# A change to a kernel

A Trainium2 kernel in Tile. Each change is traced through the code before it is run; then its result is given, and at the end why.

## The inputs

From the reference program:

~~~python
D_MODEL = 1024
BATCH = 1
SEQ = 1024
DEPTH = 1
CHUNK = 64
Q_BLOCK = 128
EPS = 1e-6
NEG_BIG = -1e30
EXP_CLIP = 60.0
D_MIX = D_MODEL
N_MIXERS = 4
GROUP_W = D_MIX // N_MIXERS
S5_CH = 16
S5_GROUPS = GROUP_W // S5_CH
S5_STATE = 64
S5_DT_MIN = 1e-3
S5_DT_MAX = 1e-1
HG_HEADS = 4
HG_DH = GROUP_W // HG_HEADS
FOX_HEADS = 4
FOX_DH = GROUP_W // FOX_HEADS
ML_HEADS = 4
ML_DH = GROUP_W // ML_HEADS
ML_CONV = 4
D_FF = int(math.ceil(8 * D_MODEL / 3 / 256)) * 256
COL_WIDTHS = (GROUP_W,) * 8 + (FOX_HEADS,) + (GROUP_W,) * 4 + (ML_HEADS, ML_HEADS)
D_IN = sum(COL_WIDTHS)
SPLIT_IDX = tuple(int(c) for c in np.cumsum(COL_WIDTHS)[:-1])
F32 = jnp.float32
HEAD_DIM = 64
NSA_HEADS = 8
NSA_KV_HEADS = 2
NSA_GROUP = NSA_HEADS // NSA_KV_HEADS
SWA_HEADS = 8
SWA_KV_HEADS = 2
SWA_GROUP = SWA_HEADS // SWA_KV_HEADS
NSA_WIDTH = NSA_HEADS * HEAD_DIM
SWA_WIDTH = SWA_HEADS * HEAD_DIM
NSA_KV_WIDTH = NSA_KV_HEADS * HEAD_DIM
SWA_KV_WIDTH = SWA_KV_HEADS * HEAD_DIM
def setup_inputs(seed=0):
    out = dict(first_inputs(seed))
    for name, value in second_inputs(seed + 1).items():
        if name != "x":
            out[name + "_2"] = value
    return out
def setup_inputs(seed=0):
    import zlib
    import numpy as np
    out = dict(_drawn_inputs(seed))
    spreads = {}
    factors = {'s5_lambda_re': 200.0,
     'ln_ffn_post': 2.883,
     'norm_mix_g_2': 4.737,
     'cmp_pos_k_2': 8.0,
     'cmp_pos_v_2': 3.692,
     'norm_ffn_g_2': 2.892,
     'b_group_2': 4.493,
     'b_expert_2': 5.617,
     'norm_final_g_2': 22.858,
     'sinks_2': 54.188}
    for name, (base, spread) in spreads.items():
        noise = np.random.default_rng([zlib.crc32(name.encode()), seed]).standard_normal(out[name].shape)
        drawn = base * np.exp(spread * noise) if base else spread * noise
        out[name] = jnp.asarray(drawn.astype(out[name].dtype))
    for name, factor in factors.items():
        out[name] = (out[name] * factor).astype(out[name].dtype)
    return out
~~~

## The kernel

This version passes the check below. Parts that the changes do not touch are left out, as marked.

~~~python
import math
from functools import partial
from contextlib import ExitStack, nullcontext
import concourse.bass as bass
import concourse.tile as tile
from concourse import mybir
from concourse._compat import with_exitstack
from concourse.masks import make_identity
F32 = mybir.dt.float32
FR = mybir.dt.float32r
BF = mybir.dt.bfloat16
I32 = mybir.dt.int32
# ... lines 13 to 17 left out
P = 128
T = 1024
D = 1024
KT = D // P
NT = T // P
DFF = 2816
NEG = -1e30
EPS = 1e-6
HD = 64
def dap(t, offset, dims):
    return bass.AP(tensor=t.tensor, offset=t.offset + offset, ap=dims)
class Kern:
    def __init__(self, ctx, tc, ins, out, dbg=None):
# ... lines 31 to 41 left out
        nc.vector.tensor_scalar(yi, x.bitcast(I32), 1, None, op0=ALU.logical_shift_right)
        nc.vector.tensor_scalar(yi, yi, -1.0, 1597463007.0, op0=ALU.mult, op1=ALU.add)
        a = pool.tile([p, n], F32, tag=f"rsq_a{n}", name="rsq_a")
        for _ in range(3):
# ... lines 46 to 49 left out
    def mean_rstd(self, pool, ss, n, width, eps=EPS):
        ms = pool.tile([ss.shape[0], n], F32, tag=f"ms{n}", name="ms")
        self.nc.vector.tensor_scalar(ms, ss, 1.0 / width, eps, op0=ALU.mult, op1=ALU.add)
        return self.rsqrt(pool, ms, n)
    def split(self, raw, hi, lo, eng=None, after=None):
# ... lines 55 to 57 left out
    def split_ps(self, ps, hi, lo, scale=1.0):
        self.nc.scalar.activation(hi, ps, AF.Copy, scale=scale)
        self.nc.vector.scalar_tensor_tensor(lo, ps, scale, hi.bitcast(F32), op0=ALU.mult, op1=ALU.subtract)
    def load_w(self, pool, src, c0, n, kt=KT, tag="w", width=None, eng=None, raw_bufs=None, ring=None):
# ... lines 62 to 64 left out
        hi = (ring or pool).tile([P, kt, width], FR, tag=tag + "h", name=tag + "h")
# ... lines 66 to 76 left out
    def norm_T(self, pool, psum, load_tile, gain0, hi, lo, sq_tile, col0=0, tiles=range(NT), keep=None):
        nc = self.nc
        tiles = list(tiles)
        for h0 in range(0, len(tiles), 4):
            grp = tiles[h0:h0 + 4]
            xs, ss = [], pool.tile([P, 4], F32, tag="n_ss", name="n_ss")
# ... lines 83 to 145 left out
    def gemm_w(self, src, c0, n=P):
        return self.load_w(self.ws, src, c0, n, width=P, raw_bufs=self.raws, ring=self.wring)
    def gemm_fm(self, src, c0, consume, n=P, w=None, halves=range(2)):
# ... lines 149 to 154 left out
    def gemm_tm(self, src, c0, n, consume, halves=range(2)):
# ... lines 156 to 163 left out
        self.gemm_fm(src, c0, flip, n, halves=halves)
    def block1a(self, x, ymix):
        nc, tc, i = self.nc, self.tc, self.i
        with ExitStack() as st:
# ... lines 168 to 182 left out
            with ExitStack() as gem, ExitStack() as s5:
# ... lines 184 to 190 left out
                with ExitStack() as t_:
                    tmp = pool("n_tmp", stack=t_)
                    def load(t):
                        xt = tmp.tile([P, D], F32, tag="x", name="xt", bufs=8)
                        nc.sync.dma_start(xt, x[t * P:(t + 1) * P, :])
                        return xt
                    self.norm_T(self.sm, self.pst, load, 0, *a, lambda: tmp.tile([P, D], F32, tag="sq", name="n_sq"))
# ... lines 198 to 254 left out
    def s5_prep(self, tmp):
        nc, i, sm, mx = self.nc, self.i, tmp, self.s5p
        V, G = nc.vector, nc.gpsimd
# ... lines 258 to 266 left out
        M, A, S = ALU.mult, ALU.add, ALU.subtract
# ... lines 268 to 336 left out
        for c in range(2):
# ... lines 338 to 340 left out
            for b in range(2):
                src = ps[64 * b:64 * b + 64].rearrange("n h (t g p) -> n h t g p", g=2, p=16)[:, :, :, b, :]
# ... lines 343 to 379 left out
    def s5_main(self, mx):
        nc, sm = self.nc, mx
        V = nc.vector
        M, A = ALU.mult, ALU.add
# ... lines 384 to 433 left out
        ss = sm.tile([P, 8], F32, name="s5ss")
# ... lines 435 to 451 left out
        V, G = nc.vector, nc.gpsimd
        M, A, S = ALU.mult, ALU.add, ALU.subtract
# ... lines 454 to 478 left out
        V.tensor_scalar(lb, lb, 0.0, None, op0=ALU.max)
# ... lines 480 to 585 left out
    def head_norm(self, sm, src, dst):
        nc = self.nc
        ss = sm.tile([P, 4], F32, tag="hn_ss", name="hn_ss", bufs=2)
        sq = sm.tile([P, 4, HD], F32, tag="u3", name="hn_sq", bufs=2)
# ... lines 590 to 596 left out
        nc.scalar.activation(t1, t1, AF.Exp, scale=-1.0)
        nc.scalar.activation(t1, t1, AF.Ln, bias=1.0)
        nc.vector.scalar_tensor_tensor(dst, src, 0.0, t1, op0=ALU.min, op1=ALU.subtract)
    def ml_prep(self, sm, mx):
        nc = self.nc
        V, G = nc.vector, nc.gpsimd
        M, A, S = ALU.mult, ALU.add, ALU.subtract
        qk = self.mqk = [sm.tile([P, 2, T], F32, name=f"mqk{j}") for j in range(2)]
        for j in range(4):
            src, dst = mx.tile([P, T], F32, tag="raw", name="mraw", bufs=2), qk[j // 2][:, j % 2]
# ... lines 607 to 614 left out
        V.tensor_scalar(qk[0], qk[0], 0.5, None, op0=M)
# ... lines 616 to 634 left out
        nc.scalar.activation(fl, fl, AF.Exp, scale=-1.0)
# ... lines 636 to 662 left out
    def ml_chunk(self, sm, c):
        nc = self.nc
        V, G = nc.vector, nc.gpsimd
        M, A, S = ALU.mult, ALU.add, ALU.subtract
# ... lines 667 to 691 left out
        E = sm.tile([P, 4, P], F32, tag="mE", name="mE", bufs=2)
# ... lines 693 to 720 left out
        nc.scalar.activation(og, og, AF.Tanh, scale=0.5)
        V.tensor_scalar(og, og, 0.5, 0.5, op0=M, op1=A)
# ... lines 723 to 727 left out
        V, G = nc.vector, nc.gpsimd
        M, A, S = ALU.mult, ALU.add, ALU.subtract
# ... lines 730 to 744 left out
    def fox_tile(self, t):
        nc, at = self.nc, self.att
        V = nc.vector
        M, S = ALU.mult, ALU.subtract
# ... lines 749 to 751 left out
        Q = at.tile([P, 4, P], FR, tag="Q", name="f_Q", bufs=2)
# ... lines 753 to 756 left out
        nc.scalar.activation(Q, qr, AF.Copy, scale=0.125)
# ... lines 758 to 773 left out
    def bcast(self, pool, src, name, eng=None):
# ... lines 775 to 777 left out
    def mix_ffn(self, x, ymix, hmid, h1):
        nc, tc, i = self.nc, self.tc, self.i
        V, G = nc.vector, nc.gpsimd
        NF = DFF // P
        M, A, S = ALU.mult, ALU.add, ALU.subtract
        with ExitStack() as st:
# ... lines 784 to 841 left out
            def normed(xs):
                n = len(xs)
                ss = wk.tile([P, n], F32, tag=f"n_ss{n}", name="n_ss")
# ... lines 845 to 888 left out
            for g in range(2):
                for t in range(4 * g, 4 * g + 4):
                    xt = xtile()
# ... lines 892 to 897 left out
                    ss = wk.tile([P, 2, 1], F32, tag="o_ss", name="o_ss")
# ... lines 899 to 905 left out
            for half in range(2):
                hh = []
                for f in range(NF // 2):
# ... lines 909 to 931 left out
                    def add(ps, u, name):
# ... lines 933 to 942 left out
                    for m in range(2):
                        E = G if f else V
# ... lines 945 to 958 left out
                def following(B):
# ... lines 960 to 963 left out
                    xs = []
# ... lines 965 to 974 left out
                ss = [wk.tile([P, 2, 2], F32, tag="p_ss", name="p_ss") for _ in range(2)]
# ... lines 976 to 1014 left out
    def block2a(self, gT, oab, qd, mo):
        nc, tc, i = self.nc, self.tc, self.i
        with ExitStack() as st, ExitStack() as dead:
# ... lines 1018 to 1039 left out
            with tc.high_priority(offset=200):
                first = {c0: self.gemm_w(i["w_in_2"], c0) for c0 in (512, 640)}
            a = [half.tile([P, KT, 512], FR, name="a1_" + c) for c in ("hi", "lo")]
            self.a_half[1] = [[b[:, k] for b in a] for k in range(KT)]
            with tc.tile_pool(name="b_tmp", bufs=1, reuse_waits="tile") as tmp:
# ... lines 1045 to 1080 left out
    def v_tile(self, nm):
        return self.xs.tile([P, NT, P], F32, tag="x", name="v_" + nm)
# ... lines 1083 to 1108 left out
    def q_gemm(self, c0, kind, slopes):
        nc = self.nc
        for c in range(4):
            g = c // 2
            def consume(h, ps, c=c, g=g):
                Q = self.att.tile([P, 2, 512], FR, tag="Qs", name="Qs", bufs=2)
                for b in range(2):
                    sc = 0.125 / slopes[2 * c + b]
                    src = ps[64 * b:64 * b + 64]
                    hi, lo = Q[64 * g:64 * g + 64, b], Q[64 - 64 * g:128 - 64 * g, b]
                    nc.scalar.activation(hi, src, AF.Copy, scale=sc)
                    nc.vector.scalar_tensor_tensor(lo, src, sc, hi.bitcast(F32), op0=ALU.mult, op1=ALU.subtract)
# ... lines 1121 to 1124 left out
    def q_load(self, kind, g, t):
        Q = self.att.tile([P, 4, P], FR, tag="Q", name="Q")
        self.nc.sync.dma_start(Q.bitcast(F32), self.qd[kind, g, t])
        return Q
    def quad(self, scores, n, bias, scale, vfn, sink=None):
        nc = self.nc
        V = nc.vector
# ... lines 1132 to 1137 left out
        for h0 in range(0, 4, gh):
            sb = at.tile([P, T], F32, tag="at_sb", name="at_sb")
            if n <= 512:
                sps = self.pss.tile([P, 512], F32, tag="s", name="at_s")
            for j in range(min(gh, 4)):
                hd = h0 + j
                mm = []
                for c0 in range(0, n, 512):
# ... lines 1146 to 1151 left out
                    V.tensor_tensor_reduce(out=sb[:, j * n + c0:j * n + c1], in0=sp, in1=bias(hd)[:, c0:c1], scale=scale(hd),
                                           scalar=-3e38, op0=ALU.add, op1=ALU.max, accum_out=mm[-1])
# ... lines 1154 to 1160 left out
                nc.scalar.activation(p, p, AF.Exp, bias=m[:, hd:hd + 1], accum_out=z[:, hd:hd + 1])
            w = min(gh, 4) * n
            pT = at.tile([P, T], F32, tag="at_pT", name="at_pT", bufs=2)
# ... lines 1164 to 1175 left out
        if sink is not None:
            zs = at.tile([P, 4], F32, tag="at_zs", name="at_zs")
            V.tensor_tensor(zs, sink, m, ALU.add)
            nc.scalar.activation(zs, zs, AF.Exp)
            V.tensor_tensor(z, z, zs, ALU.add)
        V.reciprocal(z, z)
        return o, z
    def att_consts(self, sm):
        nc = self.nc
        G = nc.gpsimd
        self.dist = sm.tile([P, T + P], F32, name="dist")
        self.dwin = sm.tile([P, 384], F32, name="dwin")
        self.dswa = sm.tile([P, 256], F32, name="dswa")
        for t, n in ((self.dist, T + P), (self.dwin, 384), (self.dswa, 256)):
# ... lines 1190 to 1197 left out
        G.iota(self.dcmp, pattern=[[-P, NT], [16, 64]], base=31, channel_multiplier=0,
               allow_small_or_imprecise_dtypes=True)
        G.affine_select(out=self.dcmp, in_=self.dcmp, pattern=[[P, NT], [-16, 64]], compare_op=ALU.is_ge, fill=NEG,
                        base=-31, channel_multiplier=1)
        self.mcmp0 = sm.tile([P, 64], F32, name="mcmp0")
        G.memset(self.mcmp0, 1.0)
        G.affine_select(out=self.mcmp0, in_=self.mcmp0, pattern=[[-16, 64]], compare_op=ALU.is_ge, fill=0.0,
                        base=-31, channel_multiplier=1)
# ... lines 1206 to 1218 left out
        self.blk = sm.tile([16, T], BF, name="blk")
        G.memset(self.blk, NEG)
        v = self.blk.rearrange("j (b k) -> j b k", k=64)
        G.affine_select(out=v, in_=v, pattern=[[1, 16], [0, 64]], compare_op=ALU.is_equal, fill=0.0,
                        base=0, channel_multiplier=-1)
# ... lines 1224 to 1226 left out
    def sinks(self, sm):
# ... lines 1228 to 1232 left out
        for h in range(8):
            nc.vector.scalar_tensor_tensor(self.snk[:, h:h + 1], pos, 2.0 ** (-8.0 * (h + 1) / 16), self.snk[:, h:h + 1],
                                           op0=ALU.mult, op1=ALU.add)
    def compress(self, tmp, first):
        nc, sm, i = self.nc, self.sm, self.i
        V = nc.vector
# ... lines 1239 to 1251 left out
        for half in range(2):
            for kp, c0 in zip(kps, first):
                def consume(h, ps, kp=kp):
                    for g in range(2):
                        for d in range(2):
                            dst = kp[64 * d:64 * d + 64, g, 256 * h:256 * h + 256]
                            src = ps[64 * g:64 * g + 64].rearrange("p (m d) -> p m d", d=2)[:, :, d]
                            if (g + d) % 2:
                                V.tensor_copy(dst, src)
                            else:
                                nc.scalar.copy(dst, src)
                self.gemm_fm(i["w_in_2"], c0, consume, w=first[c0] if half == 0 else None, halves=[half])
        for kind, kp in zip("kv", kps):
            w1 = [tmp.tile([P, 16, P], F32, tag="w1", name="w1" + kind, bufs=3) for _ in range(2)]
            for m in range(2):
                nc.sync.dma_start(w1[m], i["cmp_w1_" + kind + "_2"][:, m * P:(m + 1) * P].rearrange("(l p) f -> p l f", p=P))
            w2 = tmp.tile([P, 2, 64], F32, tag="w2c", name="w2c", bufs=2)
            nc.sync.dma_start(w2, i["cmp_w2_" + kind + "_2"].rearrange("(m p) d -> p m d", p=P))
            hid = tmp.tile([P, 2, 2, 64], F32, tag="cp", name="hid", bufs=2)
            for m in range(2):
# ... lines 1272 to 1277 left out
                V.tensor_scalar(hid[:, m], ps[:, :, 0:64], pb, None, op0=ALU.add)
                th = tmp.tile([P, 2, 64], F32, tag="cpT", name="cth", bufs=2)
                nc.scalar.activation(th, hid[:, m], AF.Tanh, scale=0.5)
                V.scalar_tensor_tensor(hid[:, m], th, 1.0, hid[:, m], op0=ALU.add, op1=ALU.mult)
            ps = self.pst.tile([P, 2, 64], F32, tag="t", name="c2_ps")
            if kind == "k":
                for m in range(2):
                    nc.tensor.matmul(ps[0:64], w2[:, m], hid[:, m], start=(m == 0), stop=(m == 1))
                for g in range(2):
                    for d in range(2):
                        nc.scalar.activation(self.kcA[64 * d:64 * d + 64, g], ps[0:64, g], AF.Copy, scale=0.5)
# ... lines 1289 to 1291 left out
            else:
                for g in range(2):
                    for d in range(2):
                        for m in range(2):
                            nc.tensor.matmul(ps[64 * d:64 * d + 64, g], hid[:, m, g], w2[:, m],
                                             start=(m == 0), stop=(m == 1))
                nc.scalar.activation(self.vc, ps, AF.Copy, scale=0.5)
# ... lines 1299 to 1303 left out
    def swa(self, g, t, kv, slopes):
        nc = self.nc
        (kA, kL), v = kv
        Q = self.q_load(0, g, t)
# ... lines 1308 to 1315 left out
    def nsa(self, g, t, slc, win, slopes):
        nc, sm, at = self.nc, self.sm, self.att
        V = nc.vector
        M, A, S = ALU.mult, ALU.add, ALU.subtract
# ... lines 1320 to 1322 left out
        Q = self.q_load(1, g, t)
# ... lines 1324 to 1362 left out
        for br in range(2):
# ... lines 1364 to 1367 left out
            else:
                o, rz = self.quad(scores, (t + 1) * P, lambda hd: self.dist[:, T - t * P:], lambda hd: slopes[4 * g + hd],
# ... lines 1370 to 1375 left out
    def select(self, p, t4):
        nc, sm = self.nc, self.sm
        V = nc.vector
        pc = sm.tile([P, 68], F32, tag="pc", name="pc", bufs=2)
        V.memset(pc[:, 0:1], 0.0)
        V.tensor_reduce(pc[:, 1:65], p.rearrange("t h c -> t c h"), AX.X, ALU.add)
# ... lines 1382 to 1384 left out
        V.tensor_reduce(r3, pv[:, :, 0:3], AX.X, ALU.add)
        V.tensor_tensor(imp, pv[:, :, 3], pc[:, 0:64].rearrange("t (j c) -> t j c", c=4)[:, :, 0], ALU.add)
        V.scalar_tensor_tensor(imp, imp, 0.5, r3, op0=ALU.mult, op1=ALU.add)
        V.tensor_tensor(imp, imp, self.sfree[:, t4], ALU.mult)
        V.tensor_tensor(imp, imp, self.sfix[:, t4], ALU.add)
# ... lines 1390 to 1399 left out
    def o_pair(self, j, name):
        return [self.op.tile([P, 4, T], FR, tag=f"{c}{j}", name=f"{name}{c}{j}") for c in "hl"]
    def attended(self, oab):
        ot = [self.o_pair(j, "o") for j in range(2)]
        for g in range(2):
            ys = [self.xs.tile([P, D], F32, tag="x", name="ot") for _ in range(4)]
            for t, y in enumerate(ys):
                self.nc.sync.dma_start(y, oab[(4 * g + t) * P:(4 * g + t + 1) * P])
            for k in range(KT):
                ps = self.pst.tile([P, 512], F32, tag="t", name="n_ps")
                for j, y in enumerate(ys):
# ... lines 1411 to 1413 left out
    def block2b(self, h1, gT, ot, x2d, xnd, rp):
        nc, tc, i = self.nc, self.tc, self.i
        V = nc.vector
        M, A, S = ALU.mult, ALU.add, ALU.subtract
        self.route_consts(rp)
        self.pm = rp.tile([P, 2, NT], F32, name="posm")
        with ExitStack() as st:
            pool = lambda name, bufs=1, **k: st.enter_context(
                tc.tile_pool(name=name, bufs=bufs, reuse_waits="tile", **k))
            slot = self.eslot
            wk = pool("m_wk", 2)
            big = pool("m_big")
            xp = pool("m_x", 2)
# ... lines 1427 to 1430 left out
            mix = [[slot([P, 4, 512], F32, "mix") for _ in range(2)] for _ in range(2)]
            wo = []
            for j, n in enumerate(("w_a_2", "w_b_2")):
                for f in range(KT):
                    early = j == 0 and f < 2
                    if f % 4 == 0 or j == 0 and f == 2:
                        f0, nf = f, 2 if j == 0 and f < 4 else 4
                        raw = xp.tile([P, 4, 256], F32, tag="x", name="wab_r") if early else slot([P, 4, P * nf], F32, "wab_r")
# ... lines 1439 to 1446 left out
                    if early:
                        gts, g0 = (xp if f == 0 else wk).tile([P, 1, T], F32, tag="x" if f == 0 else "xT", name="gt", bufs=2 - f), f
                    elif f % 2 == 0:
                        gts, g0 = slot([P, 2, T], F32, "gt"), f
                    if f == g0:
                        n2 = gts.shape[1]
                        nc.sync.dma_start(gts, gT[j * D + f * P:j * D + (f + n2) * P].rearrange("(f p) t -> p f t", p=P))
# ... lines 1454 to 1465 left out
                raws = [slot([P, 2, D], F32, "wor") for _ in range(2)]
                for k, r in enumerate(raws):
# ... lines 1468 to 1482 left out
            def project(t, h):
                c = slice(512 * h, 512 * h + 512)
                if h == 0:
                    tiles[t] = (xp.tile([P, D], F32, tag="x", name="x2t"), wk.tile([P, D], F32, tag="xn", name="xn"),
                                wk.tile([P, 2], F32, tag="ss", name="r_ss"))
# ... lines 1488 to 1492 left out
                xt, xn, ss = tiles[t][:3]
                ps = psm.tile([P, 512], F32, tag="m", name="wo_ps")
                self.mm3(ps, [(mt[t][:, 0, k], mt[t][:, 1, k], *[w[:, k % 4, c] for w in wo[k // 4]]) for k in range(KT)])
                V.tensor_tensor(xt[:, c], xt[:, c], ps, A)
                nc.scalar.activation(xn[:, c], xt[:, c], AF.Square, accum_out=ss[:, h:h + 1])
            def router(t, h):
                s = slice(t * P, (t + 1) * P)
                xt, xn, ss = tiles[t][:3]
                if h == 0:
                    tiles[t] += (wk.tile([P, KT, P], F32, tag="xT", name="r_xT", bufs=1), pst.tile([P, 36], F32, tag="t", name="l_ps"))
                xT, lps = tiles[t][3:]
                ps = psm.tile([P, 4, P], F32, tag="m", name="r_ps")
                for k in range(4):
                    nc.tensor.transpose(ps[:, k], xt[:, (4 * h + k) * P:(4 * h + k + 1) * P], self.ident)
                nc.scalar.copy(xT[:, 4 * h:4 * h + 4], ps)
                for k in range(4 * h, 4 * h + 4):
                    nc.tensor.matmul(lps, xT[:, k], gc[:, k], start=(k == 0), stop=(k == KT - 1))
                if h == 0:
                    return
                nc.gpsimd.dma_start(x2d[s, :], xt)
                V.tensor_tensor(ss[:, 0:1], ss[:, 0:1], ss[:, 1:2], A)
                r = self.mean_rstd(wk, ss[:, 0:1], 1, D)
                V.scalar_tensor_tensor(self.lg[:, t], lps, r, br, op0=M, op1=A)
                V.scalar_tensor_tensor(xn, xt, r, gn, op0=M, op1=M)
                nc.gpsimd.dma_start(xnd[s, 0:D], xn)
                if t in (3, 6, 7):
                    t0 = {3: 0, 6: 4, 7: 7}[t]
                    self.top2(t0, t + 1 - t0)
                    nc.sync.dma_start(xnd[t0 * P:(t + 1) * P, D:D + 2].rearrange("(t p) k -> p t k", p=P), self.rw[:, t0:t + 1])
                    self.places(prt, t0, t + 1 - t0, tab, t == NT - 1)
# ... lines 1523 to 1529 left out
    E = 32
    NX = 15
    SX = 1
    def eslot(self, shape, dt, name, tag="s"):
        return self.slots.tile(shape, dt, tag=tag, name=name, bufs=10 if tag == "s" else 2)
    def route_consts(self, rp):
        nc = self.nc
        V, G = nc.vector, nc.gpsimd
        E, NX = self.E, self.NX
        self.lg = rp.tile([P, NT, 36], F32, name="logits")
        self.iot = rp.tile([P, P], F32, name="iota128")
        G.iota(self.iot, pattern=[[1, P]], base=0, channel_multiplier=0, allow_small_or_imprecise_dtypes=True)
        self.bef = rp.tile([P, P], BF, name="before")
        self.onesb = rp.tile([P, P], BF, name="onesb")
        G.memset(self.onesb, 1.0)
        G.affine_select(out=self.bef, in_=self.onesb, pattern=[[1, P]], compare_op=ALU.is_gt, fill=0.0,
                        base=0, channel_multiplier=-1)
        self.aval = rp.tile([P, 2, NT, 2], F32, name="aval")
        G.iota(self.aval[:, :, :, 0], pattern=[[T, 2], [P, NT]], base=-4096, channel_multiplier=0,
# ... lines 1549 to 1551 left out
        self.gpad = rp.tile([P, NT, 8], F32, name="gpad")
        G.memset(self.gpad, -3e38)
        t = lambda n, shape, d=F32: rp.tile(shape, d, name=n)
# ... lines 1555 to 1557 left out
        self.el, self.ein = t("el", [P, NT, 4, 8]), t("ein", [P, NT, 8])
        self.rw, self.eid = t("rw", [P, NT, 2]), t("eid", [P, 2, NT])
        self.oh, self.both = t("oh", [P, 2, NT, E], BF), t("both", [P, NT, E], BF)
        self.pos = t("pos", [P, NT, E])
        self.prod = t("prod", [P, 2, NT, E])
        self.slot, self.sloti = t("slot", [P, 2, NT]), t("sloti", [P, 2, NT], I32)
        self.first = t("first", [P, 2, NT])
# ... lines 1565 to 1570 stand in the diff
    def top2(self, t0, n):
        nc = self.nc
        V = nc.vector
        M, A, S = ALU.mult, ALU.add, ALU.subtract
        s = slice(t0, t0 + n)
        L = self.lg[:, s]
        m8, i8, grp, pg, e1, e4, og, el, ein = (a[:, s] for a in (
            self.m8, self.i8, self.grp, self.pg, self.e1, self.e4, self.og, self.el, self.ein))
        V.tensor_copy(self.gpad[:, s, 0:4], L[:, :, 0:4])
        for t in range(t0, t0 + n):
# ... lines 1581 to 1590 left out
        for t in range(t0, t0 + n):
# ... lines 1592 to 1608 left out
    def places(self, pp, t0, n, tab, last):
        nc = self.nc
        V = nc.vector
        M, A = ALU.mult, ALU.add
        E = self.E
        s = slice(t0, t0 + n)
        ps = pp.tile([P, n, E], F32, tag="pos", name="pos_ps")
        for j in range(n):
            for t2 in range(t0 + j + 1):
                nc.tensor.matmul(ps[:, j], self.bef if t2 == t0 + j else self.onesb, self.both[:, t2],
                                 start=(t2 == 0), stop=(t2 == t0 + j))
        V.tensor_copy(self.pos[:, s], ps)
        for k in range(2):
            V.tensor_tensor(self.prod[:, k, s], self.pos[:, s], self.oh[:, k, s], M)
        V.tensor_reduce(self.slot[:, :, s], self.prod[:, :, s], AX.X, A)
        V.tensor_copy(self.sloti[:, :, s], self.slot[:, :, s])
        V.tensor_scalar(self.sloti[:, :, s], self.sloti[:, :, s], 127, None, op0=ALU.bitwise_and)
        V.tensor_scalar(self.first[:, :, s], self.slot[:, :, s], 128.0, None, op0=ALU.is_lt)
        V.tensor_tensor(self.fval[:, :, s], self.aval[:, :, s], self.first[:, :, s, None].to_broadcast([P, 2, n, 2]), M)
        pm = self.pm
        V.tensor_copy(pm[:, :, s], self.sloti[:, :, s])
        for k in range(2):
            V.tensor_tensor(self.bv[:, k, s], self.oh[:, k, s, None, :].to_broadcast([P, n, 2, E]),
                            self.fval[:, k, s, :, None].to_broadcast([P, n, 2, E]), M)
            for t in range(t0, t0 + n):
                V.tensor_scalar(self.sel[:, k, t], self.iot, pm[:, k, t:t + 1], None, op0=ALU.is_equal)
        for t in range(t0, t0 + n):
            for k in range(2):
                for a in range(2):
                    nc.tensor.matmul(tab, self.sel[:, k, t], self.bv[:, k, t, a], start=(t + k + a == 0),
                                     stop=(last and t == t0 + n - 1 and k + a == 2))
    def table(self, tab, c0, n):
# ... lines 1641 to 1647 stand in the diff
        M, A, S = ALU.mult, ALU.add, ALU.subtract
        E, NX = self.E, self.NX
        xf, xi = self.xf, self.xi
        ps = pp.tile([P, E], F32, tag="pos", name="cnt_ps")
        for t in range(NT):
            nc.tensor.matmul(ps, self.onesb, self.both[:, t], start=(t == 0), stop=(t == NT - 1))
        V.tensor_scalar(xf[:, 0], ps, -1.0, 0.0, op0=A, op1=ALU.max)
        V.tensor_copy(xi, xf[:, 0])
        V.tensor_scalar(xi, xi, 7, None, op0=ALU.logical_shift_right)
# ... lines 1657 to 1660 left out
        blk = self.first
        V.tensor_tensor(self.prod, self.oh, xf[:, None, None, 2, :].to_broadcast([P, 2, NT, E]), M)
        V.tensor_reduce(blk, self.prod, AX.X, A)
        V.tensor_tensor(self.slot, self.slot, self.pm, S)
        V.scalar_tensor_tensor(blk, self.slot, 1.0 / 128, blk, op0=M, op1=A)
        V.tensor_scalar(self.slot, self.slot, 128.0, 1000.0, op0=ALU.is_lt, op1=M)
        V.tensor_tensor(blk, blk, self.slot, S)
        V.tensor_scalar(blk, blk, -1.0, None, op0=A)
        bv = self.bv.rearrange("p k t a e -> p k t (a e)")[:, :, :, 0:2 * NX].rearrange("p k t (a e) -> p k t a e", a=2)
        for k in range(2):
            for a in range(2):
                V.tensor_tensor(bv[:, k, :, a], self.iot[:, None, 0:NX].to_broadcast([P, NT, NX]),
                                blk[:, k, :, None].to_broadcast([P, NT, NX]), ALU.is_equal)
                V.tensor_tensor(bv[:, k, :, a], bv[:, k, :, a],
                                self.aval[:, k, :, a, None].to_broadcast([P, NT, NX]), M)
        tab = pp.tile([P, NX], F32, tag="pos", name="xtab_ps")
        for t in range(NT):
            for k in range(2):
                for a in range(2):
# ... lines 1680 to 1686 stand in the diff
        V.tensor_reduce(eb[:, 0:NX], js, AX.X, A)
        V.tensor_scalar(eb[:, 0:NX], eb[:, 0:NX], float(E - 1), None, op0=ALU.min)
# ... lines 1689 to 1695 stand in the diff
        E, NX, SX = self.E, self.NX, self.SX
        with ExitStack() as st:
            pool = lambda name, bufs=1, **k: st.enter_context(
                tc.tile_pool(name=name, bufs=bufs, reuse_waits="tile", **k))
            xp = pool("e_x", 2)
            sp = pool("e_sp", 6)
            pst = pool("e_pst", 2, space=PSUM)
            psg = pool("e_psg", 2, space=PSUM)
# ... lines 1704 to 1709 stand in the diff
                w = [self.eslot([P, KT, 256], F32, "e_wg"), self.eslot([P, KT, 256], F32, "e_wu"),
                     self.eslot([P, 2, D], F32, "e_wd", tag)]
                sel = (lambda a: a[e]) if isinstance(e, int) else (lambda a: a[bass.ds(e, 1)].rearrange("o a b -> (o a) b"))
# ... lines 1713 to 1722 stand in the diff
                V.scalar_tensor_tensor(wy[:, 0:1], wy[:, 0:1], xg[:, D:D + 1], wy[:, 1:2], op0=M, op1=A)
                xT = [xp.tile([P, KT, P], FR, tag="xT" + c, name="e_xT" + c) for c in "hl"]
                for k4 in range(2):
                    ps = pst.tile([P, 4, P], F32, tag="t", name="e_tps")
# ... lines 1727 to 1734 stand in the diff
                    for k in (slice(0, 4), slice(4, 8)):
                        self.split(w[c][:, k], wh[:, k], wl[:, k], after=after)
                    self.mm3(ps[:, c], [(xT[0][:, k], xT[1][:, k], wh[:, k], wl[:, k]) for k in range(KT)])
# ... lines 1738 to 1745 stand in the diff
                hT = xp.tile([P, 2, P], F32, tag="hT", name="e_hT")
                nc.scalar.copy(hT, ps)
                yps = psy.tile([P, D], F32, tag="y", name="e_yps")
                for c in range(2):
                    for k in range(2):
                        nc.tensor.matmul(yps[:, c * 512:c * 512 + 512], hT[:, k], w2[:, k, c * 512:c * 512 + 512],
                                         start=(k == 0), stop=(k == 1))
# ... lines 1753 to 1811 stand in the diff
        dp = self.ctx.enter_context(tc.tile_pool(name="dram", bufs=1, space=DRAM))
        dt = lambda n, shape, d=F32: dp.tile(shape, d, name=n)
# ... lines 1814 to 1820 stand in the diff
                pool = lambda name, bufs=1: st.enter_context(tc.tile_pool(name=name, bufs=bufs, reuse_waits="tile"))
                self.act = pool("act")
                self.wring = pool("wring", 2)
                self.ws, self.raws = pool("w", 3), 3
                self.xs = pool("xs", 4)
                self.mix_ffn(x, ymix, hmid, h1)
                ot = self.block2a(gT, oab, dt("qd", [2, 2, NT, P, 4, P]), mo)
# ... lines 1828 to 1834 stand in the diff
        "cmp_w1_k_2", "cmp_w2_k_2", "cmp_pos_v_2", "cmp_w1_v_2", "cmp_w2_v_2", "sinks_2", "w_a_2", "w_b_2", "w_o_2",
        "norm_ffn_g_2", "w_group_2", "b_group_2", "w_expert_2", "b_expert_2", "w_gate_e_2", "w_up_e_2", "w_down_e_2",
        "norm_final_g_2"]
_LAYERED = ("w_in", "w_out", "w_ffn_gate", "w_ffn_up", "w_ffn_down", "w_in_2", "cmp_w1_k_2", "cmp_w2_k_2",
            "cmp_w1_v_2", "cmp_w2_v_2", "w_a_2", "w_b_2", "w_o_2", "w_group_2", "w_expert_2", "w_gate_e_2",
            "w_up_e_2", "w_down_e_2")
@with_exitstack
def two_block_kernel(ctx, tc, ins, out):
    ins = {n: (a[0] if n in _LAYERED else a) for n, a in ins.items()}
    Kern(ctx, tc, ins, out).run()
def kernel(**inputs):
# ... lines 1846 to 1851 left out
    arrays, ins = {}, {}
    for name in _INS:
        a = _np.ascontiguousarray(inputs[name])
        arrays[f"in_{name}_dram"] = a
        ins[name] = nc.dram_tensor(f"in_{name}_dram", a.shape, _mybir.dt.from_np(a.dtype), kind="ExternalInput").ap()
    out = nc.dram_tensor("out_0_dram", (1, T, D), F32, kind="ExternalOutput").ap()
    with _tile.TileContext(nc) as tc:
        two_block_kernel(tc, ins, out[0])
    r = _run(nc, [arrays], core_ids=[0])
    return r.results[0]["out_0_dram"]
~~~

## The check

Each version is built for the chip and then run in the instruction-level simulator with its race detector on. The run must end, and the outputs must be finite and agree with the reference within bounds. A version can fail by a data race, a semaphore race, a deadlock, NaN or inf, wrong values, a read of memory that it has not written, or a refusal by the build. The simulator fills memory that was never written with NaN and refuses most reads of bytes that still belong to an earlier tile. Tile gives a tile its slot at its first write; tiles of one tag take their slots in the order in which the code first writes them, while other ready work may be reordered; a deadlock over slots is found when the kernel is built.

## Change 1, to the kernel above

~~~diff
--- before.py
+++ after.py
@@ -1565,6 +1565,7 @@
         self.fval = t("fval", [P, 2, NT, 2])
         self.sel = t("Asel", [P, 2, NT, P], BF)
         self.bv = t("Bv", [P, 2, NT, 2, E], BF)
+        self.tokx = t("tokx", [P, E + NX], I32)
         self.didx, self.tidx = t("didx", [P, E + NX], I32), t("tidx", [P, E + NX], I32)
         self.xf = t("xf", [P, 3, E])
         self.xi = t("xi", [P, E], I32)
@@ -1641,7 +1642,8 @@
         V = self.nc.vector
         s = slice(c0, c0 + n)
         V.tensor_scalar(self.didx[:, s], tab, 4096.0, None, op0=ALU.add)
-        self.tabled = V.tensor_scalar(self.tidx[:, s], self.didx[:, s], T - 1, None, op0=ALU.bitwise_and).ins
+        V.tensor_scalar(self.tidx[:, s], self.didx[:, s], T - 1, None, op0=ALU.bitwise_and)
+        self.tabled = V.tensor_scalar(self.tokx[:, s], self.didx[:, s], 4096 + T - 1, None, op0=ALU.bitwise_and).ins
     def overflow(self, pp, rp):
         nc = self.nc
         V, G = nc.vector, nc.gpsimd
@@ -1680,7 +1682,7 @@
                     nc.tensor.matmul(tab, self.sel[:, k, t], bv[:, k, t, a], start=(t + k + a == 0),
                                      stop=(t == NT - 1 and k + a == 2))
         self.table(tab, E, NX)
-        js = rp.tile([1, NX, E], F32, name="js")
+        js = self.prod[0:1].rearrange("p k t e -> p (k t) e")[:, 0:NX]
         G.iota(js, pattern=[[1, NX], [0, E]], base=0, channel_multiplier=0, allow_small_or_imprecise_dtypes=True)
         V.tensor_tensor(js, js, xf[0:1, 1, None, :].to_broadcast([1, NX, E]), ALU.is_ge)
         eb = rp.tile([1, NX + 1], F32, name="eb")
@@ -1689,7 +1691,7 @@
         V.tensor_scalar(eb[:, NX:], xf[0:1, 1, E - 1:E], float(self.SX), None, op0=ALU.max)
         self.ebi = rp.tile([1, NX + 1], I32, name="ebi")
         V.tensor_copy(self.ebi, eb)
-    def moe(self, x2d, xnd, yc, out):
+    def moe(self, x2d, xnd, out):
         nc, tc, i = self.nc, self.tc, self.i
         V, G = nc.vector, nc.gpsimd
         M, A = ALU.mult, ALU.add
@@ -1704,6 +1706,7 @@
             psy = pool("e_psy", 1, space=PSUM)
             psh = pool("e_psh", 1, space=PSUM)
             pp = pool("e_pp", 1, space=PSUM)
+            LEAD = 2
             wg, wu, wd = i["w_gate_e_2"], i["w_up_e_2"], i["w_down_e_2"]
             def load(e, eng=nc.sync):
                 tag = "m" if isinstance(e, int) and e % 2 else "s"
@@ -1713,10 +1716,13 @@
                 for t, src in zip(w, (wg, wu, wd)):
                     self.wload = eng.dma_start(t, sel(src).rearrange("(k p) f -> p k f", p=P))
                 return w
-            def gathered(w, tidx, didx):
-                xg = xp.tile([P, D + 2], F32, tag="xg", name="e_xg", bufs=3)
+            def fetch(e, tidx, didx, tokx):
+                w = load(e)
+                xg = xp.tile([P, D + 2], F32, tag="xg", name="e_xg", bufs=LEAD + 2)
                 G.indirect_dma_start(out=xg, out_offset=None, in_=xnd,
                                      in_offset=bass.IndirectOffsetOnAxis(ap=tidx, axis=0))
+                return w, xg, didx, tokx
+            def turned(w, xg, didx, tokx):
                 wy = xp.tile([P, 2], F32, tag="wy", name="e_wy", bufs=3)
                 V.tensor_scalar(wy[:, 0:1], didx, T, None, op0=ALU.is_lt)
                 V.tensor_scalar(wy[:, 1:2], didx, T, xg[:, D + 1:D + 2], op0=ALU.is_ge, op1=M)
@@ -1727,8 +1733,8 @@
                     for k in range(4):
                         nc.tensor.transpose(ps[:, k], xg[:, (4 * k4 + k) * P:(4 * k4 + k + 1) * P], self.ident)
                     self.split_ps(ps, *[x[:, 4 * k4:4 * k4 + 4] for x in xT])
-                return w, xT, wy, didx
-            def hidden(w, xT, wy, didx, after=None):
+                return w, xT, wy, tokx
+            def hidden(w, xT, wy, tokx, after=None):
                 ps = psg.tile([P, 2, 256], F32, tag="g", name="e_gps")
                 for c in range(2):
                     wh, wl = [sp.tile([P, KT, 256], FR, tag="sp", name="e_w" + n) for n in "hl"]
@@ -1738,8 +1744,8 @@
                 h = xp.tile([P, 256], F32, tag="h", name="e_h")
                 nc.scalar.activation(h, ps[:, 0], AF.Silu)
                 V.tensor_tensor(h, h, ps[:, 1], M)
-                return w[2], h, wy, didx
-            def output(w2, h, wy, didx):
+                return w[2], h, wy, tokx
+            def output(w2, h, wy, tokx):
                 ps = psh.tile([P, 2, P], F32, tag="h", name="e_hps")
                 for k in range(2):
                     nc.tensor.transpose(ps[:, k], h[:, k * P:(k + 1) * P], self.ident)
@@ -1753,59 +1759,45 @@
                 y = xp.tile([P, D], F32, tag="y", name="e_y")
                 nc.scalar.activation(y[:, 0:512], yps[:, 0:512], AF.Copy, scale=wy[:, 0:1])
                 V.tensor_scalar(y[:, 512:], yps[:, 512:], wy[:, 0:1], None, op0=M)
-                G.indirect_dma_start(out=yc, out_offset=bass.IndirectOffsetOnAxis(ap=didx, axis=0), in_=y, in_offset=None,
-                                     bounds_check=2 * T - 1, oob_is_err=False)
-            def block(e, tidx, didx):
-                output(*hidden(*gathered(load(e), tidx, didx)))
-            ga, hi, first = {}, {}, self.tabled
-            for j in range(E + SX + 2):
-                if j < E + SX:
+                G.indirect_dma_start(out=x2d, out_offset=bass.IndirectOffsetOnAxis(ap=tokx, axis=0), in_=y, in_offset=None,
+                                     bounds_check=T - 1, oob_is_err=False, compute_op=A)
+            fe, tu, hi, first = {}, {}, {}, self.tabled
+            N = E + SX
+            for j in range(N + LEAD + 2):
+                if j < N:
                     e = j
                     if j >= E:
                         e = nc.values_load(self.ebi[0:1, j - E:j - E + 1], engines=[mybir.EngineType.SP], min_val=0, max_val=E - 1)
-                    ga[j] = gathered(load(e), self.tidx[:, j:j + 1], self.didx[:, j:j + 1])
-                if j == 0:
+                    fe[j] = fetch(e, *[a[:, j:j + 1] for a in (self.tidx, self.didx, self.tokx)])
+                if j == LEAD:
                     self.overflow(pp, self.rp)
-                if 1 <= j <= E + SX:
-                    hi[j - 1] = hidden(*ga.pop(j - 1), after=first if j < 3 else None)
-                if j >= 2:
-                    output(*hi.pop(j - 2))
+                k = j - LEAD
+                if 0 <= k < N:
+                    tu[k] = turned(*fe.pop(k))
+                if 0 <= k - 1 < N:
+                    hi[k - 1] = hidden(*tu.pop(k - 1), after=first if k < 3 else None)
+                if 0 <= k - 2 < N:
+                    output(*hi.pop(k - 2))
             with tc.issue_after(self.wload.ins):
                 fg = self.eslot([P, 2, D], F32, "f_g")[:, 0]
                 nc.sync.dma_start(fg, dap(i["norm_final_g_2"], 0, [[0, P], [1, D]]))
-                xt = [self.eslot([P, 2, D], F32, "f_x") for _ in range(NT // 2)]
-                for t in range(NT // 2):
-                    nc.sync.dma_start(xt[t], x2d[2 * t * P:(2 * t + 2) * P].rearrange("(t p) f -> p t f", p=P))
             nx = nc.values_load(self.ebi[0:1, NX:NX + 1], min_val=SX, max_val=NX)
             with tc.For_i(SX, nx, 1) as j:
                 e = nc.values_load(self.ebi[0:1, bass.ds(j, 1)], engines=[mybir.EngineType.SP], min_val=0, max_val=E - 1)
-                ix = xp.tile([P, 2], I32, tag="idx", name="e_idx")
-                for k, src in enumerate((self.tidx, self.didx)):
+                ix = xp.tile([P, 3], I32, tag="idx", name="e_idx")
+                for k, src in enumerate((self.tidx, self.didx, self.tokx)):
                     nc.sync.dma_start(ix[:, k:k + 1], src[:, bass.ds(j + E, 1)])
-                block(e, ix[:, 0:1], ix[:, 1:2])
+                output(*hidden(*turned(*fetch(e, *[ix[:, k:k + 1] for k in range(3)]))))
         with tc.tile_pool(name="f_y", bufs=8, reuse_waits="tile") as yp:
-            yks = [yp.tile([P, 2, D], F32, tag="yk", name="f_y") for _ in range(NT)]
-            for t, yk in enumerate(yks):
-                nc.sync.dma_start(yk, yc.rearrange("(k q) f -> q k f", k=2)[t * P:(t + 1) * P])
-            for t0 in range(0, NT, 2):
-                ss = yp.tile([P, 2], F32, tag="ss", name="f_ss")
-                for j in range(2):
-                    t = t0 + j
-                    x = xt[t // 2][:, t % 2]
-                    yk = yks[t]
-                    (V if t in (0, NT - 1) else G).tensor_tensor(x, x, yk[:, 0], A)
-                    V.tensor_tensor(x, x, yk[:, 1], A)
-                    nc.scalar.activation(yk[:, 0], x, AF.Square, accum_out=ss[:, j:j + 1])
-                r = self.mean_rstd(yp, ss, 2, D)
-                for j in range(2):
-                    t = t0 + j
-                    x = xt[t // 2][:, t % 2]
-                    if t == 4:
-                        nc.scalar.activation(x, x, AF.Copy, scale=r[:, j:j + 1])
-                        G.tensor_tensor(x, x, fg, M)
-                    else:
-                        V.scalar_tensor_tensor(x, x, r[:, j:j + 1], fg, op0=M, op1=M)
-                    nc.sync.dma_start(out[t * P:(t + 1) * P, :], x)
+            xs = [yp.tile([P, D], F32, tag="x", name="f_x") for _ in range(NT)]
+            for t, x in enumerate(xs):
+                nc.sync.dma_start(x, x2d[t * P:(t + 1) * P])
+            for t, x in enumerate(xs):
+                ss = yp.tile([P, 1], F32, tag="ss", name="f_ss")
+                nc.scalar.activation(yp.tile([P, D], F32, tag="sq", name="f_sq", bufs=2), x, AF.Square, accum_out=ss)
+                r = self.mean_rstd(yp, ss, 1, D)
+                V.scalar_tensor_tensor(x, x, r, fg, op0=M, op1=M)
+                nc.sync.dma_start(out[t * P:(t + 1) * P, :], x)
     def run(self):
         tc, i = self.tc, self.i
         self.consts()
@@ -1814,7 +1806,6 @@
         x = i["x"][0]
         ymix, hmid, h1 = dt("ymix", [T, D]), dt("hmid", [T, D]), dt("h1", [T, D])
         gT, oab, x2d, xnd = dt("gT", [2 * D, T]), dt("oab", [T, D]), dt("x2d", [T, D]), dt("xnd", [T, D + 2])
-        yc = dt("yc", [2 * T, D])
         self.block1a(x, ymix)
         with ExitStack() as mo:
             with ExitStack() as st:
@@ -1828,7 +1819,7 @@
             self.rp = self.ctx.enter_context(tc.tile_pool(name="route", bufs=1, reuse_waits="tile"))
             self.slots = self.ctx.enter_context(tc.tile_pool(name="slots", bufs=1, reuse_waits="tile"))
             self.block2b(h1, gT, ot, x2d, xnd, self.rp)
-        self.moe(x2d, xnd, yc, self.out)
+        self.moe(x2d, xnd, self.out)
 _INS = ["x", "w_in", "gate_bias", "s5_lambda_re", "s5_lambda_im", "s5_b_re", "s5_b_im", "s5_c_re", "s5_c_im", "s5_d",
         "s5_log_dt", "s5_w_glu", "hgrn_lb_logits", "mlstm_conv_w", "mix_gain", "w_out", "ln_mix_pre", "ln_mix_post",
         "ln_ffn_pre", "ln_ffn_post", "w_ffn_gate", "w_ffn_up", "w_ffn_down", "norm_mix_g_2", "w_in_2", "cmp_pos_k_2",
~~~

### Trace

1. The hunks in order.
 - `route_consts`: new tile `tokx` [P, 47] I32, 188 bytes a partition.
 - `table`: a third instruction writes `tokx[:, s]`; `self.tabled` becomes that one.
 - `overflow`: `js` becomes a view of `prod`, partition 0, 15 of its 16 rows.
 - `moe`: `LEAD = 2`; `gathered` is divided into `fetch` and `turned`; tag `xg` goes from 3 to 4 buffers.
 - `hidden`, `output` carry `tokx`; the scatter goes to `x2d` with `compute_op=A` and `bounds_check=T - 1`.
 - The static loop becomes four stages; `overflow` moves to j = 2.
 - The `f_x` slots and their early `x2d` loads go; the dynamic loop reads three index columns.
 - The tail reads `x2d` alone; `yc` goes.

2. Index values. `aval` is based at -4096 with pattern `[[T, 2], [P, NT]]`, so a filled slot gives `tab` = 1024k + token - 4096 and an empty one 0. Then `didx` is 1024k + token, or 4096. The new mask is 4096 + 1023 = 5119, that is bit 12 and bits 0 to 9. Token 700 with k = 1 has `didx` 1724, and 1724 & 5119 = 700. Empty: 4096 & 5119 = 4096, above `bounds_check` 1023, and dropped under `oob_is_err=False`. Filled slots land on their token and empty ones nowhere. The operand is an I32 SBUF tile, as for `tidx` one line before.

3. Who writes `tokx` before its first read? `table` writes all three arrays over the same columns: `self.table(tab, E, NX)` gives 32 to 46. The call for columns 0 to 31 is among lines left out; the same call must fill `didx` and `tidx`, so `tokx` is filled with them. `fetch(32)` reads column 32 at j = 32, after `overflow` at j = 2.

4. The `js` view. `prod` is [P, 2, 8, 32], so `(k t)` has 16 rows and 0:15 is 15 by 32, the old shape. Is `prod` still wanted? Its last use is `V.tensor_reduce(blk, self.prod, ...)`, earlier in `overflow`. The iota on GpSimd writes after that VectorE read; it is the same tile, so the write-after-read dependency is tracked. No later line reads `prod`.

5. Could accumulate-add meet a repeated row? The Trainium skill's DMA page says that duplicate indices within one DMA lose addends. One scatter serves one expert's block of up to 128 slots, and a token's two choices are distinct experts as `oh` is used. An overflow block `j` also has one expert, `ebi[j]`. Repeats of 4096 are dropped. So rows within one scatter are unique.

6. Across scatters rows do repeat: token 700 may be in experts 3 and 6. The same page warns that another access landing between the accumulate's read and its write is lost, and that a shared queue does not order them. The order must come from a completion wait. `x2d` is a tile of the `dram` pool, every scatter names all of `out=x2d`, and offsets are known only at run time, so consecutive scatters form a write-after-write pair on one tile, which Tile tracks and covers with semaphores. The same covers `nc.gpsimd.dma_start(x2d[s, :], xt)` before the first scatter. The gathers read `xnd`, not `x2d`, so no expert sees another's sum.

7. Tail reads. Removing the early `f_x` loads matters: they sat before the dynamic loop and would have missed its additions. Now `nc.sync.dma_start(x, x2d[...])` comes after the loop and is a read after every scatter on the same tile. The sum is base plus both weighted outputs, which is what adding `yk[:, 0]` and `yk[:, 1]` gave; only rounding order differs.

8. Loop trips, N = 33. j = 0, 1: fetch 0 and 1. j = 2: fetch 2, overflow, turned 0. j = 3: fetch 3, turned 1, hidden 0. j = 4: fetch 4, turned 2, hidden 1, output 0. j = 20: fetch 20, turned 18, hidden 17, output 16. j = 36: k = 34, output 32. Every dictionary entry is popped once. `after=first` holds for k = 1, 2, hidden 0 and 1 as before, and `first` is captured before `overflow` reassigns `self.tabled`.

9. Slots of tag "s", 10 buffers. Even experts take three, odd ones two plus one "m". Experts 0 to 3 fill 3 + 2 + 3 + 2 = 10. At j = 4, `e_wg` and `e_wu` can take those released by hidden 0, and `e_wd` needs one more, released by hidden 1 or output 0, which stand later in the code. A cycle? Output 0 needs `h`, `wy`, expert 0's down weights and PSUM; none depends on load 4. SP carries only loads there, so a waiting load holds up no compute. Tag "m": the load for expert 5 waits for output 1, equally free of load 5. Late loads cost time, not progress.

10. GpSimd queue. Gather j stands ahead of scatter j-4. It needs `xg` of j-4, released by turned(j-4), two trips earlier; with 4 buffers only j-1 and j-2 are still live. Other tags: `wy` holds k, k-1, k-2 in 3; `xT` holds k and k-1 in 2. The iota of `js` waits on VectorE work that depends on routing alone. No cycle appears; whether `split` uses GpSimd is in lines left out, but it would need only an earlier load.

11. Space. During `moe` growth is 4104 for `xg` and 192 for `tokx`, with 1920 of `js` returned, so about 2.4 KiB. Printed large tags: 98304 slots + 49152 `sp` + 16384 `xT` + 16416 `xg` + 8192 `y` + 4096 for `h` and `hT` = 192544, and the printed route tiles add about 17 KiB. That is near 210000 of about 212,800; constants and some route tiles are left out, so the exact total cannot be formed. The tail pool shrinks: 8 `yk` of 8192 become 8 of 4096 plus 2 squares.

12. Dynamic loop and tail operands. `ix` is filled in the order tidx, didx, tokx, matching `fetch`. `fg` reads only the half it loaded. `f_sq` is written as an activation output, `ss` is written by `accum_out` before `mean_rstd`, and `r` is [P, 1]. The DMA page gives accumulation to GpSimd alone, and the scatter is issued there, fp32 to fp32 without a cast.

13. Weighing: no certain fault is found. The riskiest new access is the accumulating scatter into `x2d`, closed by whole-tile tracking of `out=x2d` and by the mask that yields unique rows. SBUF room and the ordering of scatters are the remaining doubts. The forecast is that the version passes.

Verdict before the run: it passes the check (chance of passing: 77 in 100).

### Result

The version passed the check.

## Why change 1 passed

A near version produced NaN or inf:

~~~text
NonfiniteError: yc_120 has 262144 nan elements, 100%
~~~

From that version to this one (the hunks that bear on the fault; 8 others are left out):

~~~diff
--- before.py
+++ after.py
@@ -1642,5 +1643,6 @@
         s = slice(c0, c0 + n)
         V.tensor_scalar(self.didx[:, s], tab, 4096.0, None, op0=ALU.add)
-        self.tabled = V.tensor_scalar(self.tidx[:, s], self.didx[:, s], T - 1, None, op0=ALU.bitwise_and).ins
+        V.tensor_scalar(self.tidx[:, s], self.didx[:, s], T - 1, None, op0=ALU.bitwise_and)
+        self.tabled = V.tensor_scalar(self.tokx[:, s], self.didx[:, s], 4096 + T - 1, None, op0=ALU.bitwise_and).ins
     def overflow(self, pp, rp):
         nc = self.nc
@@ -1754,57 +1760,43 @@
                 nc.scalar.activation(y[:, 0:512], yps[:, 0:512], AF.Copy, scale=wy[:, 0:1])
                 V.tensor_scalar(y[:, 512:], yps[:, 512:], wy[:, 0:1], None, op0=M)
-                G.indirect_dma_start(out=yc, out_offset=bass.IndirectOffsetOnAxis(ap=didx, axis=0), in_=y, in_offset=None,
-                                     bounds_check=2 * T - 1, oob_is_err=False, compute_op=ALU.add)
-            def block(e, tidx, didx):
-                output(*hidden(*gathered(load(e), tidx, didx)))
-            ga, hi, first = {}, {}, self.tabled
-            for j in range(E + SX + 2):
-                if j < E + SX:
+                G.indirect_dma_start(out=x2d, out_offset=bass.IndirectOffsetOnAxis(ap=tokx, axis=0), in_=y, in_offset=None,
+                                     bounds_check=T - 1, oob_is_err=False, compute_op=A)
+            fe, tu, hi, first = {}, {}, {}, self.tabled
+            N = E + SX
+            for j in range(N + LEAD + 2):
+                if j < N:
                     e = j
                     if j >= E:
                         e = nc.values_load(self.ebi[0:1, j - E:j - E + 1], engines=[mybir.EngineType.SP], min_val=0, max_val=E - 1)
-                    ga[j] = gathered(load(e), self.tidx[:, j:j + 1], self.didx[:, j:j + 1])
-                if j == 0:
+                    fe[j] = fetch(e, *[a[:, j:j + 1] for a in (self.tidx, self.didx, self.tokx)])
+                if j == LEAD:
                     self.overflow(pp, self.rp)
-                if 1 <= j <= E + SX:
-                    hi[j - 1] = hidden(*ga.pop(j - 1), after=first if j < 3 else None)
-                if j >= 2:
-                    output(*hi.pop(j - 2))
+                k = j - LEAD
+                if 0 <= k < N:
+                    tu[k] = turned(*fe.pop(k))
+                if 0 <= k - 1 < N:
+                    hi[k - 1] = hidden(*tu.pop(k - 1), after=first if k < 3 else None)
+                if 0 <= k - 2 < N:
+                    output(*hi.pop(k - 2))
             with tc.issue_after(self.wload.ins):
                 fg = self.eslot([P, 2, D], F32, "f_g")[:, 0]
                 nc.sync.dma_start(fg, dap(i["norm_final_g_2"], 0, [[0, P], [1, D]]))
-                xt = [self.eslot([P, 2, D], F32, "f_x") for _ in range(NT // 2)]
-                for t in range(NT // 2):
-                    nc.sync.dma_start(xt[t], x2d[2 * t * P:(2 * t + 2) * P].rearrange("(t p) f -> p t f", p=P))
             nx = nc.values_load(self.ebi[0:1, NX:NX + 1], min_val=SX, max_val=NX)
             with tc.For_i(SX, nx, 1) as j:
                 e = nc.values_load(self.ebi[0:1, bass.ds(j, 1)], engines=[mybir.EngineType.SP], min_val=0, max_val=E - 1)
-                ix = xp.tile([P, 2], I32, tag="idx", name="e_idx")
-                for k, src in enumerate((self.tidx, self.didx)):
+                ix = xp.tile([P, 3], I32, tag="idx", name="e_idx")
+                for k, src in enumerate((self.tidx, self.didx, self.tokx)):
                     nc.sync.dma_start(ix[:, k:k + 1], src[:, bass.ds(j + E, 1)])
-                block(e, ix[:, 0:1], ix[:, 1:2])
+                output(*hidden(*turned(*fetch(e, *[ix[:, k:k + 1] for k in range(3)]))))
         with tc.tile_pool(name="f_y", bufs=8, reuse_waits="tile") as yp:
-            yks = [yp.tile([P, 2, D], F32, tag="yk", name="f_y") for _ in range(NT)]
-            for t, yk in enumerate(yks):
-                nc.sync.dma_start(yk, yc.rearrange("(k q) f -> q k f", k=2)[t * P:(t + 1) * P])
-            for t0 in range(0, NT, 2):
-                ss = yp.tile([P, 2], F32, tag="ss", name="f_ss")
-                for j in range(2):
-                    t = t0 + j
-                    x = xt[t // 2][:, t % 2]
-                    yk = yks[t]
-                    (V if t in (0, NT - 1) else G).tensor_tensor(x, x, yk[:, 0], A)
-                    V.tensor_tensor(x, x, yk[:, 1], A)
-                    nc.scalar.activation(yk[:, 0], x, AF.Square, accum_out=ss[:, j:j + 1])
-                r = self.mean_rstd(yp, ss, 2, D)
-                for j in range(2):
-                    t = t0 + j
-                    x = xt[t // 2][:, t % 2]
-                    if t == 4:
-                        nc.scalar.activation(x, x, AF.Copy, scale=r[:, j:j + 1])
-                        G.tensor_tensor(x, x, fg, M)
-                    else:
-                        V.scalar_tensor_tensor(x, x, r[:, j:j + 1], fg, op0=M, op1=M)
-                    nc.sync.dma_start(out[t * P:(t + 1) * P, :], x)
+            xs = [yp.tile([P, D], F32, tag="x", name="f_x") for _ in range(NT)]
+            for t, x in enumerate(xs):
+                nc.sync.dma_start(x, x2d[t * P:(t + 1) * P])
+            for t, x in enumerate(xs):
+                ss = yp.tile([P, 1], F32, tag="ss", name="f_ss")
+                nc.scalar.activation(yp.tile([P, D], F32, tag="sq", name="f_sq", bufs=2), x, AF.Square, accum_out=ss)
+                r = self.mean_rstd(yp, ss, 1, D)
+                V.scalar_tensor_tensor(x, x, r, fg, op0=M, op1=M)
+                nc.sync.dma_start(out[t * P:(t + 1) * P, :], x)
     def run(self):
         tc, i = self.tc, self.i
@@ -1815,5 +1807,4 @@
         ymix, hmid, h1 = dt("ymix", [T, D]), dt("hmid", [T, D]), dt("h1", [T, D])
         gT, oab, x2d, xnd = dt("gT", [2 * D, T]), dt("oab", [T, D]), dt("x2d", [T, D]), dt("xnd", [T, D + 2])
-        yc = dt("yc", [2 * T, D])
         self.block1a(x, ymix)
         with ExitStack() as mo:
~~~

The easiest place to break was the base of the accumulating scatter. With `compute_op=A` the DMA adds to what its destination already holds (the skill's DMA page says the accumulate reads its destination). So every destination row must hold a real value first.

Here the destination is `x2d`, which `router` fills by `nc.gpsimd.dma_start(x2d[s, :], xt)`. The residual is therefore the start value, and each expert output is added to it.

The near version kept `out=yc` and added only `compute_op=ALU.add`. `yc` was created by `dt("yc", [2 * T, D])`, and no printed line writes it before the scatters. The simulator fills unwritten memory with NaN, and NaN plus any `y` is NaN.

The message names `yc_120` with 262144 NaN elements, 100%. That is 128 × 2 × 1024, the size of one tail read into `yk` from `yc`; the whole of `yc` has 2097152. Likely that read raised it. The plain scatter before it overwrote rows and needed no start value.

The `tokx` mask, `4096 + T - 1`, maps both choices of a token to its row of `x2d` and leaves empty slots at 4096, which `bounds_check=T - 1` drops. The additions then rely on the order Tile gives accesses to `x2d`. What a chip would read from an unwritten `yc` is not run.

The trace in hindsight. The forecast was right. Step 6 decided it: it names the earlier write of `x2d` and the tracked order of the scatters. Step 7 takes the residual as the base in "The sum is base plus both weighted outputs", but no step says that an accumulate needs a written destination, the fault that the near version shows.

Step 13 is false in "the mask that yields unique rows": the mask sends both choices of a token to one row, and rows are unique in a scatter because it serves one expert (step 5).

Step 11 is false in "the printed route tiles add about 17 KiB": they add 16308 bytes without `js`, so the sum is 208852, not "near 210000". Its growth of "about 2.4 KiB" is 2376 bytes, about 2.3 KiB.

Step 2 rests on left-out lines of `aval`, step 3 on the left-out call of `table` for columns 0 to 31, and step 5 on the left-out part of `top2` for distinct experts. The pass settles the doubts over SBUF room and scatter order for the simulator.

To carry over. When a scatter is changed from overwriting to accumulating, find the line that writes each destination row before the first add, and check that the index gives unique rows in one scatter and drops the empty slots.
